# A change to a kernel

A Trainium2 kernel in raw Bass. Each change is traced through the code before it is run; then its result is given, and at the end why.

## The inputs

From the reference program:

~~~python
D_MODEL = 1024
BATCH = 1
SEQ = 1024
DEPTH = 2
DEC_BATCH = 8
DEC_SEQ = 8
PAST_LEN = 2048
PAGE_SIZE = 128
HEAD_DIM = 64
N_MIXERS = 4
GROUP_WIDTH = D_MODEL // N_MIXERS
N_HEADS_A = GROUP_WIDTH // HEAD_DIM
C_CONV = GROUP_WIDTH
CONV_WIDTH = 31
N_HEADS_C = GROUP_WIDTH // HEAD_DIM
N_BRANCH = 3
CMP_BLOCK = 32
SEL_BLOCK = 64
N_SELECT = 16
WINDOW = 512
N_GROUPS_D = GROUP_WIDTH // HEAD_DIM
CHUNK = 128
D_FF = 4 * D_MODEL
Q_BLOCK = 128
ROPE_THETA = 10000.0
EPS = 1e-6
FORCED_SCORE = 1e4
FORGET_BIAS = 4.0
SPLIT_SIZES = (GROUP_WIDTH, GROUP_WIDTH, GROUP_WIDTH, N_HEADS_A,
               2 * C_CONV,
               GROUP_WIDTH, 2 * N_BRANCH * HEAD_DIM, N_BRANCH * N_HEADS_C,
               GROUP_WIDTH, GROUP_WIDTH)
IN_WIDTH = sum(SPLIT_SIZES)
SPLIT_IDX = tuple(int(i) for i in np.cumsum(SPLIT_SIZES)[:-1])
kernel_name = 'hybrid_fox_conformer_nsa_gmlp_step'
~~~

The reference program's inputs, by name, type and shape:

~~~text
x_prompt: float32 [1, 1024, 1024]
x_sample: float32 [8, 8, 1024]
cache_fox_kv: float32 [2, 160, 128, 2, 4, 64]
cache_fox_logf: float32 [2, 160, 128, 4]
cache_nsa_kv: float32 [2, 160, 128, 4, 64]
state_nsa_win: float32 [2, 8, 512, 2, 64]
state_conv: float32 [2, 8, 30, 256]
page_table: int32 [8, 16]
norm1_g: float32 [2, 1024]
w_in: float32 [2, 1024, 2448]
fox_bf: float32 [2, 4]
fox_qn_g: float32 [2, 64]
fox_kn_g: float32 [2, 64]
conv_w: float32 [2, 31, 256]
conv_b: float32 [2, 256]
conv_ln_g: float32 [2, 256]
conv_ln_b: float32 [2, 256]
nsa_qn_g: float32 [2, 64]
nsa_kn_g: float32 [2, 3, 64]
nsa_pe: float32 [2, 2, 32, 64]
nsa_phi_k: float32 [2, 2048, 64]
nsa_phi_v: float32 [2, 2048, 64]
gmlp_ln_g: float32 [2, 256]
gmlp_ln_b: float32 [2, 256]
gmlp_ws: float32 [2, 4, 128, 128]
gmlp_bs: float32 [2, 4, 128]
gnorm_g: float32 [2, 4, 256]
w_out: float32 [2, 1024, 1024]
norm2_g: float32 [2, 1024]
w_ff1: float32 [2, 1024, 4096]
w_ff2: float32 [2, 4096, 1024]
~~~

## The kernel

This version passes the check below. Parts that the changes do not touch are left out, as marked.

~~~python
from contextlib import ExitStack
import numpy as np
import concourse.bass as bass
from concourse import mybir
F32 = mybir.dt.float32
BF16 = mybir.dt.bfloat16
I32 = mybir.dt.int32
ALU = mybir.AluOpType
ACT = mybir.ActivationFunctionType
AX = mybir.AxisListType.X
DM = 1024
SEQ = 1024
# ... lines 13 to 18 left out
NH = 4
# ... lines 20 to 28 left out
P = 128
NS = NB * NT
ROWS = SEQ + NS
QT = SEQ // P
KD = DM // P
# ... lines 34 to 49 left out
def shape_constants():
# ... lines 51 to 66 left out
    half = HD // 2
# ... lines 68 to 91 left out
    at, cols, off = {}, [], 0
# ... lines 93 to 97 left out
    return at, np.concatenate(cols, axis=1)
# ... lines 99 to 103 left out
        self.arena, self.at, self.end = arena, start, end
    def take(self, cols, dtype=F32, **shape):
# ... lines 106 to 117 left out
        self.eng, self.sem, self.n = eng, sem, 0
    def next(self):
        self.n += 1
        return self.n
# ... lines 122 to 124 left out
def build_step(nc, A, O, layers=DEPTH, stop=99):
    ctx = ExitStack()
    with ctx, nc.allow_non_contiguous_dma(reason="columns of a few elements in small tables"):
        arena = ctx.enter_context(nc.sbuf_tensor("arena", [P, ARENA_W], F32))
        PS = ctx.enter_context(nc.psum_tensor("PS", [P, 4096], F32))
        def bank(n, cols=512, dtype=F32):
            return PS[:, n * 512:n * 512 + cols]
# ... lines 132 to 142 left out
        x_s = scratch("x_s", (P, KD * ROWS))
# ... lines 144 to 151 left out
        ident, ones, triu = C("ident"), C("ones"), C("triu")
# ... lines 153 to 159 left out
        XT = fixed.take(KD * ROWS, k=KD, n=ROWS)
# ... lines 161 to 172 left out
        CTR = t1.take(CPP * P, c=CPP, n=P)
# ... lines 174 to 179 stand in the diff
        lo.at = t1.at
# ... lines 181 to 208 left out
        WMT = lo.take(4 * P, g=4, n=P)
        WM8T = lo.take(4 * NS, g=4, n=NS)
# ... lines 211 to 223 left out
        SQA = GLw[:, 0:ROWS]
# ... lines 225 to 352 left out
        def sem(name):
            return ctx.enter_context(nc.semaphore(name))
        phase_names = []
        S = {}
        def names(text):
            for n in text.split():
                S[n] = sem(n)
                phase_names.append(n)
        all_in = sem("all_in")
        go = {n: sem(f"go_{n}") for n in ("pe", "act", "dve", "sp")}
# ... lines 363 to 368 stand in the diff
        loaded_once = sem("loaded_once")
# ... lines 370 to 380 stand in the diff
        assert last_sem - first_sem == len(phase_names) - 1, (first_sem, last_sem)
        KINDS = ("fox", "sel", "win")
        UNITS = [(h, kind, QT - 1 - p if kind == "fox" else p) for h in range(NH) for p in range(QT) for kind in KINDS]
        NU = len(UNITS)
        UH_ = NU // NH
# ... lines 386 to 421 left out
        def done(key):
            return GROUP_AT[key] + 1
# ... lines 424 to 426 left out
        def group_bank(key, cols=512):
# ... lines 428 to 433 left out
        def over_tiles(e, step, chain=None, between=None):
            def peeled(t, k, m):
                step(t, k, m)
                if between and t in between:
                    between[t]()
            peeled(0, 0, 0)
            peeled(1, 1, 0)
            with e.Fori(0, 2) as i:
                if chain:
                    chain.restart()
                step(2 * i + 2, 0, i + 1)
                step(2 * i + 3, 1, i + 1)
            if chain:
                chain.restart()
            if between and 5 in between:
                between[5]()
            peeled(6, 0, 3)
            peeled(7, 1, 3)
            peeled(8, 0, 4)
        SUMS_OF = {2: [(1, 0), (1, 1)], 3: [(1, 2), (2, 0)], 4: [(2, 1), (2, 2)], 5: [(3, 0), (3, 1)], 6: [(3, 2)]}
        SUMS = [x for t in sorted(SUMS_OF) for x in SUMS_OF[t]]
        HALF_TAPS = [(0, j) for j in range(22)]
        for j in range(CW):
            HALF_TAPS += [(1, j)] + [(0, 22 + j)] * (j < CW - 22)
        TAPS_GLU, TAPS_FIRST, TAPS_TILE = 22, 18, (4, 3, 4)
# ... lines 459 to 475 left out
        DOWN_AT = (KD + 16, KD + 40)
        def pair_of(n):
            return n // 2 - 1
        def each_tile(step):
            for t in range(QT + 1):
                step(t, t % 2, t // 2)
        @block.sync
        def _(sp):
# ... lines 484 to 491 left out
            def row_in(t, k, m):
                if isinstance(t, int):
# ... lines 494 to 497 left out
                if not (isinstance(t, int) and t < 2):
                    sp.wait_ge(S["row_T"], t - 1)
                sp.dma_start(XS[k][0:rows, :], src).then_inc(S[f"row_in{k}"], 16)
            def gates_in(f, layer):
                for half in range(2):
                    n = (2 * half + f) * P
# ... lines 504 to 506 left out
                sp.dma_start(G1, A["norm1_g"][layer].rearrange("o (k p) -> p (o k)", p=P)).then_inc(g1_in, 16)
# ... lines 508 to 513 stand in the diff
                    return A[name][bass.ds(l, 1)]
                sp.dma_start(CS[0:4 * (CW - 1), :, :],
                    w("state_conv").rearrange("o (g b) r n -> (o b r) g n", g=2)).then_inc(S["ct_in"], 16)
                def spread(dst, src, name="gains"):
# ... lines 518 to 527 left out
                sp.dma_start(BS, w("gmlp_bs").rearrange("o g t -> t (o g)")).then_inc(S["gains"], 16)
                for b in range(NB):
                    sp.dma_start(BS8[b * NT:(b + 1) * NT, :], w("gmlp_bs")[:, :, 0:NT].rearrange("o g t -> t (o g)")).then_inc(S["gains"], 16)
                for c in range(2):
                    sp.dma_start(CWT[:, c, :], w("conv_w")[:, :, c * P:(c + 1) * P].rearrange("o j p -> p (o j)")).then_inc(S["gains"], 16)
                sp.dma_start(CB, w("conv_b").rearrange("o (c p) -> p (o c)", p=P)).then_inc(S["gains"], 16)
                sp.dma_start(GCB, w("gnorm_g")[:, 1, :].rearrange("o (c p) -> p (o c)", p=P)).then_inc(S["gains"], 16)
                sp.dma_start(CLG, w("conv_ln_g").rearrange("o (c p) -> p (o c)", p=P)).then_inc(S["gains"], 16)
                sp.dma_start(CLB, w("conv_ln_b").rearrange("o (c p) -> p (o c)", p=P)).then_inc(S["gains"], 16)
# ... lines 537 to 550 stand in the diff
                sp.dma_start(O["nsa_win_s"][bass.ds(l, 1), :, 0:WIN - NT], w("state_nsa_win")[:, :, NT:WIN]).then_inc(S["old_out"], 16)
                sp.dma_start(O["conv_s"][bass.ds(l, 1), :, 0:CW - 1 - NT], w("state_conv")[:, :, NT:CW - 1]).then_inc(S["old_out"], 16)
                def store_tile(t, k):
                    s = f"st{k}"
                    sp.wait_ge(S["fin"], t + 1)
                    if isinstance(t, int) and t == QT:
# ... lines 557 to 600 left out
                def head_in(h):
                    def rows_of(x, width):
                        return x[0:SEQ, h, 0:width].rearrange("(t p) d -> p t d", p=P)
                    k = h % 2
                    sp.dma_start(QN, rows_of(qc_s, HD)).then_inc(S["head_in"], 16)
                    sp.dma_start(QF, rows_of(qa_s, AUG)).then_inc(S["head_in"], 16)
                    sp.dma_start(KF, rows_of(ka_s, AUG)).then_inc(S["head_in"], 16)
                    sp.dma_start(VF[k], rows_of(va_s, HD)).then_inc(S["head_in"], 16)
# ... lines 609 to 622 left out
                def sparse_in(b):
                    row = slice(SEQ + b * NT, SEQ + (b + 1) * NT)
                    for j in range(NPG):
                        sp.dma_start(SLP[:, j, :].rearrange("p (s d) -> p s d", s=2),
                                     A["cache_nsa_kv"][bass.ds(l, 1), page_of(b, j), :, 2:4, :]
                                     .rearrange("o a p s d -> (o a p) s d")).then_inc(S["sl_in"], 16)
                    sp.dma_start(WNP, A["state_nsa_win"][bass.ds(l, 1), b:b + 1]
                                 .rearrange("o b (j p) s d -> p (o b j) (s d)", p=P)).then_inc(S["sl_in"], 16)
                    sp.dma_start(VN1[0:NT, 0:GW].rearrange("p (h d) -> p h d", h=NH), va_s[row]).then_inc(S["sl_in"], 16)
                    for n in range(2):
                        sp.dma_start(VN1[0:NT, GW + n * HD:GW + (n + 1) * HD], kvc_s[row, 3 + 2 * n, :]).then_inc(S["sl_in"], 16)
                def head_out(h):
                    for p in range(QT):
                        t = QT - 1 - p
                        sp.dma_start(o_s[t * P:(t + 1) * P, 0, h, :], OU[:, 3 * p, :]).then_inc(S["o_out"], 16)
                    sp.dma_start(o_s[0:SEQ, 2, h, :].rearrange("(t p) d -> p t d", p=P), ON).then_inc(S["o_out"], 16)
                def out_weights(n):
                    return w("w_out")[:, :, bass.ds(n * P, P)].rearrange("o (k p) n -> p (o k) n", p=P)
                def merge_in():
# ... lines 642 to 645 left out
                    sp.wait_ge(S["o_out"], 16 * 9 * (NH - 1))
# ... lines 647 to 654 left out
                sp.wait_ge(S["pt_T"], done(("q", 0, 5)))
                head_in(1)
                for u in range(NU):
                    b, o = divmod(u - FIRST, EVERY)
                    if u == 9:
                        sp.wait_ge(S["rank_ready"], 1)
                        sp.dma_start(sel_s.rearrange("b t c k -> (b t) (c k)"), RKP[0:NS].rearrange("p c s k -> p (c s k)")).then_inc(S["rank_out"], 16)
                        sp.wait_ge(*evacuated(GROUP_AT["co",]))
                        for g in range(2):
                            sp.dma_start(oc_s[4 * g:4 * g + 4].rearrange("b r d -> (b r) d"), OCS[:, g, :]).then_inc(S["rank_out"], 16)
                        sp.wait_ge(S["rank_out"], 48)
                        for c in range(4):
# ... lines 667 to 672 stand in the diff
                    if u == FIRST + EVERY * (NB - 1):
                        merge_in()
                    if u % UH_ == 3 and u > UH_:
# ... lines 676 to 684 stand in the diff
                        sp.dma_start(YB, y_s.rearrange("p (c n) -> p c n", c=2)).then_inc(S["yb_in"], 16)
                        for k in range(2):
                            sp.dma_start(WFO[k], out_weights(k)).then_inc(S["wo_in"], 16)
                for g, x in enumerate((OH, OC)):
                    sp.wait_ge(S["oc_ready"], g + 1)
                    sp.dma_start(of_s[g], x[0:32]).then_inc(S["os_out"], 16)
                sp.wait_ge(S["os_out"], 32)
# ... lines 692 to 711 left out
                sp.dma_start(XT.rearrange("p k n -> p (k n)"), x_s).then_inc(S["x_in"], 16)
# ... lines 713 to 715 left out
                for h in range(2):
# ... lines 717 to 722 left out
                    def down_block(n, k):
                        sp.wait_ge(S["w_lo"], n + DOWN_AT[h] + 1)
                        sp.dma_start(WF[k], w("w_ff2")[:, h * (DFF // 2):(h + 1) * (DFF // 2), bass.ds(n * P, P)]
                            .rearrange("o (k p) n -> p (o k) n", p=P)).then_inc(S[f"w_in{k}"], 16)
                    for k in range(2):
                        down_block(k, k)
                    if h:
                        sp.wait_ge(S["g_mm"], DOWN_AT[1] + 2)
                        after = bass.ds(l * -1 + (DEPTH - 1), 1)
# ... lines 732 to 740 stand in the diff
                if isinstance(t, int):
# ... lines 742 to 746 left out
            over_tiles(sp, row_out)
# ... lines 748 to 753 stand in the diff
        def _(pe):
            mm, tr = nc.tensor.matmul, nc.tensor.transpose
            def rows_of(t):
                return NS if isinstance(t, int) and t == QT else P
            pe.wait_ge(loaded_once, 304)
            def row_T(t, k, m):
                r = rows_of(t)
                pe.wait_ge(S[f"row_in{k}"], 16 * (m + 1))
                if not (isinstance(t, int) and t < 2):
                    pe.wait_ge(S["row_ev"], t - 1)
                for j in range(KD):
                    at = (2 * k + j // 4) * 512 + (j % 4) * P
                    last = tr(PS[:, at:at + r], XS[k][0:r, j * P:(j + 1) * P], ident[0:r, 0:r])
# ... lines 767 to 769 left out
            def sum_squares(src):
                for a, n, at in zip(STARTS, WIDTHS, SUMS_AT):
                    last = mm(PS[:, at:at + n], ones, src[:, a:a + n], start=True, stop=True)
                last.then_inc(S["sq_summed"], 1)
# ... lines 774 to 782 left out
            with pe.Fori(0, layers) as l:
                def state_T():
                    pe.wait_ge(S["ct_in"], 16)
                    n = NB // 2 * (CW - 1)
                    for g in range(2):
                        for c in range(2):
                            at = 3072 + (2 * g + c) * n
                            last = tr(PS[:, at:at + n], CS[0:n, g, c * P:(c + 1) * P], ident[0:n, 0:n])
                    last.then_inc(S["ct_T"], 1)
# ... lines 792 to 800 stand in the diff
                        for k in range(KD):
                            if f == 0 and s == 0:
                                pe.wait_ge(S["xn_ready"], k + 1)
                            for a, n in zip(STARTS, WIDTHS):
# ... lines 805 to 820 stand in the diff
                    pe.wait_ge(S["lf_ready"], t + 1)
                    if t:
                        pe.wait_ge(S["fin"], t)
                    if t < QT:
                        pe.wait_ge(S["raw_ev"], 2 * (2 * t + 3) if t < QT - 1 else 2 * PIECES + 1)
                        tr(bank(4, P), RN[k][:, NH:NH + 2, :].rearrange("p g d -> p (g d)"), ident).then_inc(S["cp_T"], 1)
                    tri, wm = (triu, WMT) if r == P else (C("btriu"), WM8T)
# ... lines 828 to 833 left out
                def piece_T(p):
# ... lines 835 to 841 left out
                    for c in range(CPP):
                        at = (4, 7)[c // 4] * 512 + c % 4 * P
                        last = tr(PS[:, at:at + P], RAW[p % 2][:, c, 0:P], ident)
                        if c % 4 == 3:
                            last.then_inc(S["raw_T"], 1)
                def piece_mm(p):
# ... lines 848 to 853 stand in the diff
                        for r in (slice(0, HD), slice(HD, P)):
# ... lines 855 to 857 left out
                def channel_sums(t):
                    for i, x in enumerate(SUMS_OF.get(t, [])):
                        n, c = x
                        if n == 1:
                            pe.wait_ge(S["conv_done"], len(HALF_TAPS))
# ... lines 863 to 865 left out
                        for h in range(2):
                            last = mm(bank((7, 4)[i], WIDTHS[c]), ones, src[:, h, :], start=h == 0, stop=h == 1)
                        last.then_inc(S["y_mm"], 1)
# ... lines 869 to 880 stand in the diff
                            piece_mm(2 * t)
# ... lines 882 to 889 left out
                        elif t == QT and c == 1:
# ... lines 891 to 894 left out
                            tr(bank(4, BLK), PE2[0:BLK, :], ident[0:BLK, 0:BLK]).then_inc(S["raw_T"], 1)
# ... lines 896 to 1217 left out
            def row_out(t, k, m):
                r = rows_of(t)
                pe.wait_ge(S["row_cp"], t + 1)
                if not (isinstance(t, int) and t < 2):
                    pe.wait_ge(S["row_ev"], t - 1)
# ... lines 1223 to 1226 left out
            over_tiles(pe, row_out)
        @block.scalar
        def _(act):
            run = nc.scalar.activation
            def rows_of(t):
                return NS if isinstance(t, int) and t == QT else P
            def cols(t):
                return bass.ds(t * P, rows_of(t)) if not isinstance(t, int) else slice(t * P, t * P + rows_of(t))
            def row_ev(t, k, m):
                r = rows_of(t)
                act.wait_ge(S["row_T"], t + 1)
                for g in range(2):
                    last = run(XT[:, 4 * g:4 * g + 4, cols(t)],
# ... lines 1240 to 1253 stand in the diff
                run(x, x, ACT.Sqrt).then_inc(S["col_rstd"], 1)
            def split_weights(k, blocks, n, pair, src=WF):
# ... lines 1256 to 1258 left out
                run(WH[k][:, 0:blocks, :], src[k][:, 0:blocks, :], ACT.Copy).then_inc(S["w_hi"], 1)
            with act.Fori(0, layers) as l:
# ... lines 1261 to 1263 left out
                root(RST, 1)
                act.wait_ge(S["ct_T"], 1)
                n = NB // 2 * (CW - 1)
                for g in range(2):
                    for c in range(2):
                        at = 3072 + (2 * g + c) * n
                        last = run(GLS[:, c, 4 * g:4 * g + 4, 0:CW - 1],
                                   PS[:, at:at + n].rearrange("p (b r) -> p b r", r=CW - 1), ACT.Copy)
                last.then_inc(S["ct_ev"], 1)
# ... lines 1273 to 1283 stand in the diff
                        run(CTR[:, 4 * n:4 * n + 4, :], bank((4, 7)[n]).rearrange("p (c n) -> p c n", c=4), ACT.Copy).then_inc(S["raw_ev"], 1)
                def compressed_in(t):
                    act.wait_ge(S["cp_T"], t + 1)
                    run(XNT[:, t, 0:P], bank(4, P), ACT.Copy).then_inc(S["cp_ev"], 1)
# ... lines 1288 to 1292 left out
                def channel_gates(t):
                    for x in SUMS_OF.get(t, []):
                        if x[0] == 1:
                            act.wait_ge(S["y_ce"], count_of(lambda y: y[0] == 1, x))
                            run(YQ[x[1]], rows_in(Yc, x[1]), ACT.Square).then_inc(S["y_sq"], 1)
                        elif x[0] == 2:
# ... lines 1299 to 1301 left out
                            run(YQ[x[1]], rows_in(Yc, x[1]), ACT.Square).then_inc(S["y_sq"], 1)
                def z_out(t, k, m):
                    r = rows_of(t)
# ... lines 1305 to 1308 left out
                    def out(c, dst, first, width, func=ACT.Copy):
# ... lines 1310 to 1312 left out
                    out(0, SQ[0:r, 0:512], 0, 512, ACT.Square)
                    if t >= 2:
                        act.wait_ge(S[f"st{k}"], 176 * m)
# ... lines 1316 to 1321 stand in the diff
                        act.wait_ge(S["raw_T"], 2 * PIECES + 1)
                        run(XNT[:, :, P:P + BLK], bank(4, BLK).unsqueeze(1).to_broadcast([P, KD, BLK]), ACT.Copy).then_inc(S["raw_ev"], 1)
                    out(2, Z[0:r, 764:1164], 0, 400)
                    out(2, SQ[0:r, 764:1152], 0, 388, ACT.Square)
# ... lines 1326 to 1341 left out
                run(CPO[0:NS, GW:2 * GW], PS[0:NS, 3840:3840 + GW], ACT.Copy).then_inc(S["tail_ev"], 1)
# ... lines 1343 to 1345 left out
                def group_out(key):
                    if EVAC_BY[GROUP_AT[key]] != "ACT":
                        return
                    act.wait_ge(S["pt_T"], GROUP_AT[key] + 1)
                    what = key[0]
                    if what == "kv":
                        n = key[1]
                        run((KST, KWT)[n // 2][0:HD, (n % 2) * 512:(n % 2 + 1) * 512], group_bank(key)[0:HD, :],
                            ACT.Copy).then_inc(S["pt_evA"], 1)
                    elif what == "q":
                        h, n = key[1:]
                        dst, r = ((QNT, HD), (QFT, AUG), (KFT, AUG))[n // 2]
                        if n >= 2:
                            act.wait_ge(S["pad_ready"], n // 2)
                        run(dst[h % 2][0:r, (n % 2) * 512:(n % 2 + 1) * 512], group_bank(key)[0:r, :],
                            ACT.Copy).then_inc(S["pt_evA"], 1)
# ... lines 1362 to 1503 left out
            def row_out(t, k, m):
# ... lines 1505 to 1509 left out
                run(XS[k][0:r, 512:1024], PS[0:r, 1024 * k + 512:1024 * k + 1024], ACT.Copy).then_inc(S["row_ev"], 1)
            over_tiles(act, row_out)
        @block.vector
        def _(dve):
            V = nc.vector
            def rows_of(t):
                return NS if isinstance(t, int) and t == QT else P
            def cols(t):
                return bass.ds(t * P, rows_of(t)) if not isinstance(t, int) else slice(t * P, t * P + rows_of(t))
# ... lines 1519 to 1523 left out
            V.tensor_copy(rows, block_rows).then_inc(S["dve_done"], 1)
# ... lines 1525 to 1529 left out
            V.tensor_copy(quads, piece_rows[:, 0:4]).then_inc(S["dve_done"], 1)
# ... lines 1531 to 1538 left out
            def add_square(n, total, parts, times=0):
                if n == 0:
                    return
                dve.wait_ge(S["sq_ready"], KD * times + n + 1)
# ... lines 1543 to 1550 stand in the diff
                if meanwhile:
                    meanwhile()
# ... lines 1553 to 1556 left out
            def row_mean(rst):
                dve.wait_ge(S["sq_summed"], 1)
# ... lines 1559 to 1569 left out
            with dve.Fori(0, layers) as l:
                chain = Chain(dve, S["dve_done"])
                dve.wait_ge(g1_in, 16 * l + 16)
                for k in range(KD):
                    V.tensor_scalar(XNT[:, k, :], XT[:, k, :], G1[:, k:k + 1], None, ALU.mult).then_inc(S["xn_ready"], 1)
                row_mean(RST)
                row_inverse(RST)
                for t in range(QT + 1):
                    r = P if t < QT else NS
                    V.tensor_tensor(GV[0:r, 0:r], RST[0:r, t * P:t * P + r], ident[0:r, 0:r], ALU.mult).then_inc(S["dve_done"], 1)
                    dve.wait_ge(S["dve_done"], chain.next())
                    V.reduce_sum(RSC[0:r, t:t + 1], GV[0:r, 0:r], AX).then_inc(S["dve_done"], 1)
# ... lines 1582 to 1584 left out
                def conv(half):
                    c, j = half
                    if j:
                        dve.wait_ge(S["conv_done"], TAP_AT[c, j - 1])
                    for y, x in ((Yc[:, c, 0:SEQ], GL[:, c, j:j + SEQ]),
                                 (Yc[:, c, SEQ:].rearrange("p (b t) -> p b t", b=NB), GLS[:, c, :, j:j + NT])):
                        if j == 0:
                            last = V.tensor_scalar(y, x, CWT[:, c, j:j + 1], CB[:, c:c + 1], ALU.mult, ALU.add)
                        else:
                            last = V.scalar_tensor_tensor(y, x, CWT[:, c, j:j + 1], y, ALU.mult, ALU.add)
                    last.then_inc(S["conv_done"], 1)
                for f in range(2):
# ... lines 1597 to 1610 stand in the diff
                                    SG[:, SEQ:ROWS].rearrange("p (b t) -> p b t", b=NB), ALU.mult)
                    V.tensor_tensor(SGL[:, f, :], GV[:, SEQ:ROWS], SG[:, SEQ:ROWS], ALU.mult).then_inc(S["glu_done"], 1)
                dve.wait_ge(S["wm_in"], 1040)
# ... lines 1614 to 1621 stand in the diff
                V.memset(GN10[:, 5:10:2, :], 1.0)
                V.memset(CARRY, 0.0)
                V.tensor_scalar(GQK[:, 0, :], GQK[:, 0, :], HD ** -0.5, None, ALU.mult)
                V.tensor_scalar(GN10[:, 0:NH, :], GN10[:, 0:NH, :], HD ** -0.5, None, ALU.mult).then_inc(S["dve_done"], 1)
                dve.wait_ge(S["dve_done"], chain.next())
                def norm_rows(t, k, m):
                    r = rows_of(t)
                    bf = lambda x, shape: x.to_broadcast(shape)
                    dve.wait_ge(S["z_ev"], 8 * t + 3)
                    if not (isinstance(t, int) and t < 2):
                        dve.wait_ge(S[f"st{k}"], 176 * m)
                    x, na, lf = EX[0:r, 36:40], EX[0:r, 32:36], LF[k][0:r, :]
                    V.tensor_tensor(x, VB[k][0:r, 256:260], BFB[0:r, :], ALU.add).then_inc(S["dve_done"], 1)
                    dve.wait_ge(S["dve_done"], chain.next())
                    V.tensor_scalar(na, x, -1.0, None, ALU.mult).then_inc(S["dve_done"], 1)
                    dve.wait_ge(S["dve_done"], chain.next())
                    V.tensor_tensor(na, x, na, ALU.min).then_inc(S["na_ready"], 1)
                    V.tensor_scalar(x, x, 0.0, None, ALU.min).then_inc(S["dve_done"], 1)
# ... lines 1640 to 1651 left out
                    V.tensor_scalar(SS18[0:r, 18:19], BN2[0:r, 1:2], float(HD), None, ALU.mult).then_inc(S["dve_done"], 1)
# ... lines 1653 to 1663 left out
                    V.tensor_tensor(t10, z10, bf(SS18[0:r, 8:18].unsqueeze(2), [r, 10, HD]), ALU.mult).then_inc(S["dve_done"], 1)
                    dve.wait_ge(S["dve_done"], chain.next())
                    V.tensor_tensor(t10, t10, GN10[0:r], ALU.mult).then_inc(S["dve_done"], 1)
# ... lines 1667 to 1674 left out
                        V.tensor_tensor(sn4[:, :, s, :], v4[:, :, 1 - s, :], sin, ALU.mult).then_inc(S["dve_done"], 1)
                        dve.wait_ge(S["dve_done"], chain.next())
                    V.tensor_tensor(rn4[:, :, 0, :], ca4[:, :, 0, :], sn4[:, :, 0, :], ALU.subtract)
                    V.tensor_tensor(rn4[:, :, 1, :], ca4[:, :, 1, :], sn4[:, :, 1, :], ALU.add).then_inc(S["dve_done"], 1)
                    dve.wait_ge(S["dve_done"], chain.next())
                    V.tensor_copy(RN[k][0:r, 5:10:2, :], z10[:, 5:10:2, :]).then_inc(S["dve_done"], 1)
                    dve.wait_ge(S["dve_done"], chain.next())
                    dve.wait_ge(S["ex_ready"], 2 * t + 1)
                    V.tensor_scalar(EX[0:r, 0:12], EX[0:r, 0:12], 1.0, None, ALU.add).then_inc(S["dve_done"], 1)
# ... lines 1684 to 1688 left out
                    V.tensor_scalar(s1, e, 2.0, None, ALU.add).then_inc(S["dve_done"], 1)
# ... lines 1690 to 1692 left out
                    V.tensor_tensor(s1, s1, e, ALU.mult).then_inc(S["dve_done"], 1)
                    dve.wait_ge(S["dve_done"], chain.next())
                    V.tensor_tensor(s2, s1, s1, ALU.mult).then_inc(S["dve_done"], 1)
                    dve.wait_ge(S["dve_done"], chain.next())
                    V.tensor_scalar(q, s2, 1.0 / 15, None, ALU.mult).then_inc(S["dve_done"], 1)
                    dve.wait_ge(S["dve_done"], chain.next())
                    for n in (13, 11, 9, 7, 5, 3):
                        V.scalar_tensor_tensor(q, q, 1.0 / n, s2, ALU.add, ALU.mult).then_inc(S["dve_done"], 1)
                        dve.wait_ge(S["dve_done"], chain.next())
                    V.scalar_tensor_tensor(q, q, 1.0, s1, ALU.add, ALU.mult).then_inc(S["dve_done"], 1)
                    dve.wait_ge(S["dve_done"], chain.next())
                    V.scalar_tensor_tensor(lf, q, -2.0, x, ALU.mult, ALU.add).then_inc(S["dve_done"], 1)
                    dve.wait_ge(S["dve_done"], chain.next())
                    dve.sem_inc(S["z_free"], 1)
                    V.tensor_scalar(vn, vd, BN2[0:r, 0:1], SS18[0:r, 18:19], ALU.subtract, ALU.mult).then_inc(S["dve_done"], 1)
                    dve.wait_ge(S["dve_done"], chain.next())
                    V.tensor_tensor(vn, vn, LNG[0:r, 0, :], ALU.mult).then_inc(S["dve_done"], 1)
# ... lines 1710 to 1717 left out
                        V.tensor_tensor(fq, sums, CARRY, ALU.add).then_inc(S["dve_done"], 1)
# ... lines 1719 to 1721 left out
                        V.tensor_copy(fq, sums).then_inc(S["dve_done"], 1)
# ... lines 1723 to 1778 left out
                V.tensor_copy(BN2[:, 0:1], new[:, 0, 4:5]).then_inc(S["dve_done"], 1)
# ... lines 1780 to 1837 left out
                        V.tensor_tensor(SC, SC, SC8.unsqueeze(2).to_broadcast([P, QT, NPB]), ALU.subtract).then_inc(S["cs_ready"], 1)
# ... lines 1839 to 1848 left out
                        V.tensor_copy(PTR[u % 2][:, a * P:a * P + w4], group_bank(key, w4)).then_inc(S["pt_evD"], 1)
# ... lines 1850 to 1861 left out
                    V.tensor_scalar(SC8, SC8, 1e-30, None, ALU.max).then_inc(S["dve_done"], 1)
# ... lines 1863 to 1865 left out
                    V.tensor_tensor(SC, SC, SC8.unsqueeze(2).to_broadcast([P, QT, NPB]), ALU.mult).then_inc(S["cp_ready"], 1)
# ... lines 1867 to 1873 left out
                    V.tensor_scalar(ri, RS[k][:, v:v + 8], 1e-30, None, ALU.max).then_inc(S["dve_done"], 1)
# ... lines 1875 to 1877 left out
                    V.tensor_tensor(ri, ri, GU[k].rearrange("p t c -> p (t c)")[:, v:v + 8], ALU.mult).then_inc(S["dve_done"], 1)
# ... lines 1879 to 1889 left out
                    V.tensor_tensor(ON, ON, ou[:, :, 1, :], ALU.add).then_inc(S["dve_done"], 1)
                    dve.wait_ge(S["dve_done"], chain.next())
                    out = ON if h < NH - 1 else OA[:, 0:QT, 1, (NH - 1) * HD:]
                    V.tensor_tensor(out, ON, ou[:, :, 2, :], ALU.add).then_inc(S["o_ready"], 1)
# ... lines 1894 to 1917 left out
                        V.tensor_tensor(PC, s4, PC4[:, 0:2].unsqueeze(2).to_broadcast([P, 2, NCB]), ALU.subtract).then_inc(S["pt_evD"], 1)
# ... lines 1919 to 1923 left out
                        V.tensor_tensor(PC, PC, PC4[:, 2:4].unsqueeze(2).to_broadcast([P, 2, NCB]), ALU.mult).then_inc(S["sm_ready"], 1)
                    elif what == "ci":
                        step(V.reduce_sum(IMP[0:NS, 0:NSB - 1], group_bank(key)[0:NS, 0:NCB].rearrange("p (j s) -> p j s", s=2), AX))
                        V.tensor_copy(PTCs[0:NCB], group_bank(key)[0:NCB, NCB:NCB + 2 * P].rearrange("p (g n) -> p g n", g=2)).then_inc(S["pt_evD"], 1)
                    elif what == "co":
                        V.tensor_copy(OCS, group_bank(key, 2 * HD).rearrange("p (g d) -> p g d", g=2)).then_inc(S["pt_evD"], 1)
# ... lines 1930 to 1941 left out
                        step(V.tensor_tensor(EQ[0:NS], EQ[0:NS], C("before", NS).rearrange("p (j i) -> p j i", j=NSB), ALU.mult))
# ... lines 1943 to 1985 left out
                        V.tensor_copy(OM[:, 1:3, b, :], out[:, GW:GW + P].rearrange("p (g d) -> p g d", g=2)).then_inc(S["pt_evD"], 1)
# ... lines 1987 to 2000 left out
                        V.tensor_tensor(by_chunk(d), by_chunk(m), wide(n), ALU.add).then_inc(S["pt_evD"], 1)
# ... lines 2002 to 2011 left out
                        V.tensor_tensor(by_chunk(d), by_chunk(d), wide(n), ALU.mult).then_inc(S["wt_ready"], 1)
                    elif what == "mw":
                        w = group_bank(key, 24).rearrange("p (g b) -> p g b", g=3)
                        V.tensor_tensor(OM, OM, w.unsqueeze(3).to_broadcast([P, 3, NB, HD]), ALU.mult).then_inc(S["pt_evD"], 1)
# ... lines 2016 to 2018 left out
                            V.tensor_copy(OH[0:32], out).then_inc(S["pt_evD"], 1)
# ... lines 2020 to 2154 left out
            def row_cp(t, k, m):
# ... lines 2156 to 2158 left out
                V.tensor_copy(XO[k][:, :, 0:r], XT[:, :, cols(t)]).then_inc(S["row_cp"], 1)
            over_tiles(dve, row_cp)
        @block.gpsimd
        def _(pool):
            G = nc.gpsimd
            def release(first, last, entry, ways, stored=None):
                pool.drain()
                if stored is not None:
                    pool.wait_ge(S["os_out"], stored)
                    pool.sem_inc(S["os_stored"], 1)
# ... lines 2169 to 2171 left out
                for s in ways.values():
                    pool.sem_inc(s, 1)
# ... lines 2174 to 2180 left out
            with pool.Fori(0, layers) as l:
                def raw_in(p):
# ... lines 2183 to 2192 stand in the diff
                                         bass.IndirectOffsetOnAxis(block_rows[:, b:b + 1], 0)).then_inc(lfp_in, 16)
# ... lines 2194 to 2210 left out
                for n in range(4):
                    G.memset(PADDED[HD:P, n * 2 * SEQ:(n + 1) * 2 * SEQ], 0.0).then_inc(S["pad_ready"], 1)
                pool.wait_ge(S["pad_ready"], 4)
                fox_in(1)
                def fox_landed(b):
                    pool.wait_ge(fox_in_sem[b % 2], 64 * l + 16 * (b // 2 + 1))
                    pool.sem_inc(S["fox_ready"], 1)
                def later(b):
                    if b:
                        pool.wait_ge(S["pt_T"], done(("ds", b - 1, 3)))
# ... lines 2221 to 2227 left out
                for b in range(1, NB):
                    later(b)
                    fox_landed(b)
                    if b < NB - 1:
                        pool.wait_ge(S["pt_T"], done(("pv", b - 1)))
# ... lines 2233 to 2279 left out
~~~

## The check

Each version is built for the chip and then run in the instruction-level simulator with its race detector on. The run must end, and the outputs must be finite and agree with the reference within bounds. A version can fail by a data race, a semaphore race, a deadlock, NaN or inf, wrong values, a read of memory that it has not written, or a refusal by the build. The simulator fills memory that was never written with NaN and refuses most reads of bytes that still belong to an earlier tile.

## Change 1, to the kernel above

~~~diff
--- before.py
+++ after.py
@@ -174,6 +174,7 @@
         g1 = Layout(arena, glu_at + NB * NPG * NH, t1.at)
         SQ2 = g1.take(2 * ROWS, k=2, n=ROWS)
         SG, RST = SQ2[:, 0, :], SQ2[:, 1, :]
+        SQT = [SQ2[:, n, 0:KD * P].rearrange("p (k n) -> p k n", k=KD) for n in range(2)]
         GV = g1.take(ROWS)
         WMr = g1.take(4 * P, g=4, n=P)
         WM8r = g1.take(4 * NS, g=4, n=NS)
@@ -363,6 +364,7 @@
         lfp_in = sem("lfp_in")
         requests_in = sem("requests_in")
         g1_in = sem("g1_in")
+        x_out = sem("x_out")
         wg_in = [sem(f"wg_in{f}") for f in range(2)]
         raw_in_sem = [sem(f"raw_in{k}") for k in range(2)]
         fox_in_sem = [sem(f"fox_in{k}") for k in range(2)]
@@ -370,11 +372,11 @@
         quad_out = sem("quad_out")
         names("act_done dve_done")
         names("col_inv col_mean col_rstd row_mean row_rstd row_in0 row_in1 row_T row_ev row_out0 row_out1 row_cp")
-        names("sq_ready sq_added sq_summed xn_ready w_tok gains glu_mm glu_in glu_sig glu_done")
+        names("sq_ready sq_added sq_summed xn_ready xt_free w_tok gains glu_mm glu_ev glu_in glu_sig glu_done")
         names("ct_in ct_T ct_ev wm_in wm_raw wm_T wm_ev")
         names("raw_T raw_ev phi_in pe_in cp_T cp_ev kvc_mm conv_done y_mm y_ms y_rt y_ce y_sq y_no y_sg y_si y_fin z_mm z_ev z_free na_ready ex_ready lf_ready small_mm fin st0 st1 tail_T tail_ev tail_out y_out old_out")
         names("tot_ready lat_mm lat_ready suf_ready fl_ready")
-        names("x_out x_in head_in gate_in kv4_in fox_ready sl_in snb_in rank_ready rank_out q_in aux_in ocb_in os_out oc_ready sm_ready ce2 dmx dex ee_ready wt_ready vb_ready s_mm nm_ready p_ready pt_T pt_evA pt_evD pv_mm o_done cs_ready ce_ready cp_ready o_ready o_out pad_ready")
+        names("x_in head_in gate_in kv4_in fox_ready sl_in snb_in rank_ready rank_out q_in aux_in ocb_in os_out oc_ready sm_ready ce2 dmx dex ee_ready wt_ready vb_ready s_mm nm_ready p_ready pt_T pt_evA pt_evD pv_mm o_done cs_ready ce_ready cp_ready o_ready o_out pad_ready")
         names("od_in oh_in gn_in yb_in wo_in od_norm sq_in ss_ready h3_sq oa_hi u_hi oa_ready oa_T oa_ev y_hi")
         names("g2_in xh_ready xl_ready w_in0 w_in1 w_hi w_lo g_mm g_ev u_ready")
         first_sem, last_sem = S[phase_names[0]].num, S[phase_names[-1]].num
@@ -508,6 +510,11 @@
             first = slice(0, 1)
             over_tiles(sp, row_in, between={5: lambda: (norm_in(first), gates_in(0, first))})
             gates_in(1, first)
+            def store_residual(n):
+                sp.dma_start(x_s[:, n * ROWS:(n + 1) * ROWS], XT[:, n, :]).then_inc(x_out, 16)
+            sp.wait_ge(S["row_ev"], QT + 1)
+            for n in range(KD):
+                store_residual(n)
             arrive(sp, "sp")
             with sp.Fori(0, layers) as l:
                 def w(name):
@@ -537,14 +544,11 @@
                 for a, b in ((0, 512), (512, C_GLU), (C_GLU, 1156), (1156, 1424), (1424, TOKW)):
                     src = a if a < C_GLU else a - C_GLU + C_NSA
                     sp.dma_start(Wt[:, :, a:b], w("w_in")[:, :, src:src + b - a].rearrange("o (k p) n -> p (o k) n", p=P)).then_inc(S["w_tok"], 16)
-                sp.wait_ge(S["xn_ready"], KD)
-                sp.dma_start(x_s, XT.rearrange("p k n -> p (k n)")).then_inc(S["x_out"], 16)
                 sp.dma_start(WMr, w("gmlp_ws").rearrange("o g t s -> t (o g) s")).then_inc(S["wm_in"], 16)
                 for b in range(NB):
                     for c in range(NB):
                         sp.dma_start(WM8r[b * NT:(b + 1) * NT, :, c * NT:(c + 1) * NT],
                             w("gmlp_ws")[:, :, 0:NT, 0:NT].rearrange("o g t s -> t (o g) s")).then_inc(S["wm_in"], 16)
-                sp.wait_ge(S["x_out"], 16)
                 sp.dma_start(PHI[0:HD], w("nsa_phi_k").rearrange("o (c d) e -> d (o c) e", d=HD)).then_inc(S["phi_in"], 16)
                 sp.dma_start(PHI[HD:P], w("nsa_phi_v").rearrange("o (c d) e -> d (o c) e", d=HD)).then_inc(S["phi_in"], 16)
                 sp.dma_start(PE2[0:BLK, :].rearrange("p (s d) -> p s d", s=2), w("nsa_pe").rearrange("o s c d -> c (o s) d")).then_inc(S["pe_in"], 16)
@@ -667,6 +671,11 @@
                             for h in range(NH):
                                 r = 32 * c + h * NT
                                 sp.dma_start(SNB[r:r + NT], sel_s[:, :, c, :].rearrange("b t k -> t b k")).then_inc(S["snb_in"], 16)
+                    if u % UH_ == 2 and UH_ < u < (NH - 1) * UH_:
+                        h = u // UH_ - 1
+                        sp.wait_ge(S["pv_mm"], (h + 1) * UH_)
+                        sp.wait_ge(S["pt_T"], done(("q", h + 1, 5)))
+                        head_in(h + 2)
                     if 1 <= b < NB and o == 0:
                         sp.wait_ge(S["pt_T"], done(("pv", b - 1)))
                         sparse_in(b)
@@ -676,9 +685,6 @@
                         h = u // UH_ - 1
                         sp.wait_ge(S["o_ready"], h + 1)
                         head_out(h)
-                        if h + 2 < NH:
-                            sp.wait_ge(S["pt_T"], done(("q", h + 1, 5)))
-                            head_in(h + 2)
                     if u == LAST:
                         sp.wait_ge(S["pt_T"], done(("pv", NB - 1)))
                         sp.dma_start(OCB[0:32], oc_s.rearrange("b r d -> r b d")).then_inc(S["ocb_in"], 16)
@@ -732,9 +738,14 @@
                         norm_in(after)
                         for f in range(2):
                             gates_in(f, after)
-                    with sp.Fori(0, KD // 2 - 1) as i:
-                        for k in range(2):
-                            down_block(2 * i + 2 + k, k)
+                    for n in range(2, KD):
+                        down_block(n, n % 2)
+                        if h:
+                            sp.wait_ge(S["g_ev"], DOWN_AT[1] + n + 1)
+                            store_residual(n - 2)
+                for n in range(KD - 2, KD):
+                    sp.wait_ge(S["g_ev"], DOWN_AT[1] + n + 3)
+                    store_residual(n)
                 arrive(sp, "sp")
             def row_out(t, k, m):
                 sp.wait_ge(S["row_ev"], t + 1)
@@ -748,6 +759,7 @@
             for f in range(2):
                 sp.wait_ge(wg_in[f], 32 * (layers + 1))
             sp.wait_ge(g1_in, 16 * (layers + 1))
+            sp.wait_ge(x_out, 128 * (layers + 1))
             sp.wait_ge(S["row_out0"], 16 * 5)
             sp.wait_ge(S["row_out1"], 16 * 4)
         @block.tensor
@@ -792,9 +804,9 @@
                 sum_squares(SQA)
                 for f in range(2):
                     pe.wait_ge(wg_in[f], 32 * l + 32)
-                    if f:
-                        pe.wait_ge(S["glu_done"], 1)
                     for s in range(2):
+                        if f:
+                            pe.wait_ge(S[("glu_ev", "glu_in")[s]], 1)
                         if f == 0 and s == 1:
                             pe.wait_ge(S["col_mean"], 1)
                             state_T()
@@ -805,16 +817,16 @@
                                 last = mm(PS[:, 1536 * s + a:1536 * s + a + n],
                                           Wg[:, k, (2 * s + f) * P:(2 * s + f + 1) * P],
                                           XNT[:, k, a:a + n], start=k == 0, stop=k == KD - 1)
-                    last.then_inc(S["glu_mm"], 1)
-                pe.wait_ge(S["wm_raw"], 2)
-                for g in range(4):
-                    last = tr(PS[:, 3584 + g * P:3584 + (g + 1) * P], WMr[:, g, :], ident)
-                last.then_inc(S["wm_T"], 1)
-                pe.wait_ge(S["glu_done"], 2)
-                for g in range(4):
-                    last = tr(PS[0:NS, g * NS:(g + 1) * NS], WM8r[0:NS, g, :], ident[0:NS, 0:NS])
-                last.then_inc(S["wm_T"], 1)
-                pe.wait_ge(S["wm_ev"], 2)
+                        last.then_inc(S["glu_mm"], 1)
+                def mixing_T():
+                    pe.wait_ge(S["wm_raw"], 2)
+                    for g in range(4):
+                        last = tr(bank(5)[:, g * P:(g + 1) * P], WMr[:, g, :], ident)
+                    last.then_inc(S["wm_T"], 1)
+                    pe.wait_ge(S["ct_ev"], 1)
+                    for g in range(4):
+                        last = tr(bank(6)[0:NS, g * NS:(g + 1) * NS], WM8r[0:NS, g, :], ident[0:NS, 0:NS])
+                    last.then_inc(S["wm_T"], 1)
                 pe.wait_ge(S["w_tok"], 80)
                 def small(t, k):
                     r = rows_of(t)
@@ -848,6 +860,7 @@
                     g, part = divmod(p, PIECES // 4)
                     if p == 0:
                         pe.wait_ge(S["phi_in"], 32)
+                        pe.wait_ge(S["wm_ev"], 2)
                     for c in range(CPP):
                         if c % 4 == 0:
                             pe.wait_ge(S["raw_ev"], 2 * p + c // 4 + 1)
@@ -869,12 +882,17 @@
                 def z_step(t, k, m):
                     r = rows_of(t)
                     for c, (a, b) in enumerate(CHUNKS):
+                        if t == 0 and c in (0, 3):
+                            pe.wait_ge(S["glu_in" if c else "glu_ev"], 2)
                         if t:
                             pe.wait_ge(S["z_ev"], 8 * (t - 1) + (2, 5, 7, 8)[c])
                         for j in range(KD):
                             last = mm(PS[0:r, c * 512:c * 512 + b - a], XNT[:, j, t * P:t * P + r], Wt[:, j, a:b],
                                       start=j == 0, stop=j == KD - 1)
                         last.then_inc(S["z_mm"], 1)
+                        if t == 0 and c == 1:
+                            pe.wait_ge(S["glu_in"], 2)
+                            mixing_T()
                         if t < QT and c == 1:
                             piece_T(2 * t)
                         elif t < QT and c == 2:
@@ -1240,14 +1258,15 @@
                                PS[:, (2 * k + g) * 512:(2 * k + g + 1) * 512].rearrange("p (j n) -> p j n", j=4)[:, :, 0:r],
                                ACT.Copy)
                 last.then_inc(S["row_ev"], 1)
-            over_tiles(act, row_ev)
+                act.wait_ge(S["row_ev"], t + 1)
+                if not (isinstance(t, int) and t < 2):
+                    act.wait_ge(S["sq_added"], t - 1)
+                run(SQT[k][:, :, 0:r], XT[:, :, cols(t)], ACT.Square).then_inc(S["sq_ready"], 1)
+            each_tile(row_ev)
             def square(n, total, parts, times=0):
                 if n >= 3:
                     act.wait_ge(S["sq_added"], (KD - 1) * times + n - 2)
                 run(parts[n % 2] if n else total, XT[:, n, :], ACT.Square).then_inc(S["sq_ready"], 1)
-            act.wait_ge(S["row_ev"], QT + 1)
-            for n in range(KD):
-                square(n, SQA, (SG, RST))
             arrive(act, "act")
             def root(x, n):
                 act.wait_ge(S["col_mean"], n)
@@ -1273,11 +1292,12 @@
                 for f in range(2):
                     act.wait_ge(S["glu_in"], f + 1)
                     run(SG, SG, ACT.Sigmoid).then_inc(S["glu_sig"], 1)
-                act.wait_ge(S["wm_T"], 1)
-                run(WMT, PS[:, 3584:4096].rearrange("p (g n) -> p g n", g=4), ACT.Copy).then_inc(S["wm_ev"], 1)
-                act.wait_ge(S["wm_T"], 2)
-                run(WM8T[0:NS], PS[0:NS, 0:4 * NS].rearrange("p (g n) -> p g n", g=4), ACT.Copy).then_inc(S["wm_ev"], 1)
                 act.wait_ge(S["glu_done"], 2)
+                def mixing_in():
+                    act.wait_ge(S["wm_T"], 1)
+                    run(WMT, bank(5).rearrange("p (g n) -> p g n", g=4), ACT.Copy).then_inc(S["wm_ev"], 1)
+                    act.wait_ge(S["wm_T"], 2)
+                    run(WM8T[0:NS], bank(6, 4 * NS)[0:NS].rearrange("p (g n) -> p g n", g=4), ACT.Copy).then_inc(S["wm_ev"], 1)
                 def piece_out(p):
                     for n in range(2):
                         act.wait_ge(S["raw_T"], 2 * p + n + 1)
@@ -1316,6 +1336,8 @@
                     out(1, VB[k][0:r, :], 0, 260)
                     out(1, Z[0:r, 512:764], 260, 252)
                     out(1, SQ[0:r, 512:764], 260, 252, ACT.Square)
+                    if t == 0:
+                        mixing_in()
                     if t < QT:
                         piece_out(2 * t)
                     else:
@@ -1543,8 +1565,10 @@
                 if n >= 2:
                     dve.wait_ge(S["sq_added"], (KD - 1) * times + n - 1)
                 V.tensor_tensor(total, total, parts[n % 2], ALU.add).then_inc(S["sq_added"], 1)
-            for n in range(KD):
-                add_square(n, SQA, (SG, RST))
+            def row_squares(t, k, m):
+                dve.wait_ge(S["sq_ready"], t + 1)
+                V.reduce_sum(SQA[:, cols(t)], SQT[k][:, :, 0:rows_of(t)].rearrange("p k n -> p n k"), AX).then_inc(S["sq_added"], 1)
+            each_tile(row_squares)
             arrive(dve, "dve")
             def rstd(out, sums, count, which, n, meanwhile=None):
                 V.tensor_scalar(out, sums, 1.0 / count, EPS, ALU.mult, ALU.add).then_inc(S[f"{which}_mean"], 1)
@@ -1597,14 +1621,18 @@
                     if f:
                         dve.wait_ge(S["gains"], 432)
                         dve.wait_ge(S["ct_ev"], 1)
-                        dve.wait_ge(S["x_out"], 16)
+                        dve.wait_ge(S["xt_free"], 1)
                         dve.wait_ge(S["glu_done"], 1)
-                        for half in HALF_TAPS[:TAPS_GLU]:
+                        for half in HALF_TAPS[:TAPS_GLU - 6]:
                             conv(half)
-                    dve.wait_ge(S["glu_mm"], f + 1)
+                    dve.wait_ge(S["glu_mm"], 2 * f + 1)
+                    V.tensor_tensor(GV, PS[:, 0:ROWS], RST, ALU.mult).then_inc(S["glu_ev"], 1)
+                    if f:
+                        for half in HALF_TAPS[TAPS_GLU - 6:TAPS_GLU]:
+                            conv(half)
+                    dve.wait_ge(S["glu_mm"], 2 * f + 2)
                     V.tensor_tensor(SG, PS[:, 1536:1536 + ROWS], RST, ALU.mult).then_inc(S["glu_in"], 1)
-                    V.tensor_tensor(GV, PS[:, 0:ROWS], RST, ALU.mult).then_inc(S["dve_done"], 1)
-                    dve.wait_ge(S["dve_done"], chain.next())
+                    dve.wait_ge(S["glu_ev"], f + 1)
                     dve.wait_ge(S["glu_sig"], f + 1)
                     V.tensor_tensor(GL[:, f, CW - 1:], GV[:, 0:SEQ], SG[:, 0:SEQ], ALU.mult)
                     V.tensor_tensor(GLS[:, f, :, CW - 1:], GV[:, SEQ:ROWS].rearrange("p (b t) -> p b t", b=NB),
@@ -1614,8 +1642,7 @@
                 V.tensor_tensor(WMr, WMr, C("tril").unsqueeze(1).to_broadcast([P, 4, P]), ALU.mult).then_inc(S["wm_raw"], 1)
                 V.tensor_tensor(WM8r[0:NS], WM8r[0:NS], C("btril", NS).unsqueeze(1).to_broadcast([NS, 4, NS]),
                                 ALU.mult).then_inc(S["wm_raw"], 1)
-                dve.wait_ge(S["glu_mm"], 2)
-                dve.wait_ge(S["wm_T"], 2)
+                dve.wait_ge(S["glu_mm"], 4)
                 for x in ZA:
                     V.memset(x[:, 0:NH, HD + 1:HD + 2], 1.0)
                     V.memset(x[:, NH:2 * NH, HD:HD + 1], 1.0)
@@ -2183,10 +2210,10 @@
                     G.indirect_dma_start(RAW[p % 2].rearrange("p c n -> p (c n)"), None,
                                          A["cache_nsa_kv"].rearrange("l n (q r) c d -> (l n q) (r c d)", r=CPP),
                                          bass.IndirectOffsetOnAxis(piece_rows[:, p:p + 1], 0)).then_inc(raw_in_sem[p % 2], 16)
-                pool.wait_ge(S["x_out"], 16)
+                pool.wait_ge(S["xt_free"], 1)
                 raw_in(0)
                 raw_in(1)
-                pool.wait_ge(S["glu_mm"], 2)
+                pool.wait_ge(S["glu_mm"], 4)
                 for b in range(NB):
                     G.indirect_dma_start(LF2[:, b * NPG:(b + 1) * NPG, :].rearrange("p n h -> p (n h)"), None,
                                          A["cache_fox_logf"].rearrange("l n (q r) h -> (l n q) (r h)", r=NPG),
~~~

### Trace

**Step 1, the hunks in order.**
- Layout: `SQT`, two `[P, KD, P]` views over `SQ2` (hence over `SG` and `RST`).
- Semaphores: `x_out` leaves the phase list and becomes a one-time semaphore. `xt_free` and `glu_ev` join `names(...)`.
- SP before the loop: `store_residual(n)`, eight stores of XT to `x_s`, each adding 16 to `x_out`.
- SP in the layer: the wait for `xn_ready`, the whole-XT store and the wait `S["x_out"], 16` go.
- SP heads: `head_in(h + 2)` moves from position 3 to position 2, behind `pv_mm`.
- SP end of layer: the down-projection loop is unrolled, and residual blocks are stored after `g_ev`. A final `x_out` wait is added.
- PE: GLU waits per half, `glu_mm` counts 4, the mixing transposes move to banks 5 and 6 inside `z_step`, and `piece_mm` waits for `wm_ev`.
- ACT: the row squares are fused into `row_ev`; `mixing_in` is called in `z_out`.
- DVE: `row_squares`, `glu_ev`, waits on `xt_free`, split taps.
- Pool: waits on `xt_free`, and `glu_mm` 4.

**Step 2, SQT size and turn-taking.** With NS = 64 and SEQ = 1024, ROWS = 1088, while a view needs KD * P = 8 * 128 = 1024 columns of its row, so it fits. ACT writes `SQT[k]` at t = 0 and t = 1 unguarded. At t = 2 it waits for `sq_added` 1, which is the reduce of tile 0, the previous user of `SQT[0]`. At t = 5 the wait is 4, covering tile 3. At t = 8 it is 7, covering tile 6. The reader waits for `sq_ready` t + 1. ACT reads the XT columns after `act.wait_ge(S["row_ev"], t + 1)`, so the copies that wrote them have completed. Nine reduces fill SQA columns 0 to 1087, the last over 64 rows. Both squares and reduces use integer t, because `each_tile` is unrolled. This closes.

**Step 3, the first residual store.** SP waits for `row_ev` 9 before eight stores of `XT[:, n, :]`. All of XT has been written by then. In layer l the expected total before reuse of XT is 128 * (l + 1). The closing wait of 128 * (layers + 1) is 384 for two layers: 128 initially plus 128 per layer. The total agrees.

**Step 4, GLU at f = 0.** PE s = 0 writes columns 0 to 1087 (banks 0 to 2) and `glu_mm` becomes 1. DVE waits for 2 * 0 + 1 = 1, writes GV and raises `glu_ev` to 1. PE s = 1 writes columns 1536 to 2623 (banks 3 to 5) and `glu_mm` becomes 2. DVE writes SG, and `glu_in` becomes 1. `state_T` uses columns from 3072, bank 6, apart from these. ACT applies the sigmoid, and `glu_sig` becomes 1. DVE waits for `glu_ev` 1 before reading GV, which replaces the removed `chain.next()` together with its removed increment, so the chain count stays in step. `glu_done` becomes 1.

**Step 5, GLU at f = 1 on PE.** For s = 0, PE waits for `glu_ev` 1 and rewrites banks 0 to 2; DVE's read is complete. For s = 1, PE waits for `glu_in` 1 and rewrites banks 3 to 5. `glu_mm` reaches 3 and 4. PE needs nothing from DVE's second pass here.

**Step 6, GLU at f = 1 on DVE.** The waits are `gains` 432, `ct_ev` 1, `xt_free` 1, `glu_done` 1. Question: who raises `xt_free`? The name is new in this diff, so no unchanged line can use it: the old program had no such key in `S`. The diff's own uses are:
- its place in `names("sq_ready ... xt_free ...")`;
- `dve.wait_ge(S["xt_free"], 1)`;
- `pool.wait_ge(S["xt_free"], 1)`.

No `.then_inc(S["xt_free"], ...)` and no `sem_inc` on it appears. The SP hunk that used to provide the signal, through `.then_inc(S["x_out"], 16)`, has three removals and no additions; its sizes, 14 to 11, agree with that. `store_residual` raises only `x_out`.

Could a generic increment reach it? `release` has `for s in ways.values(): pool.sem_inc(s, 1)`, and `ways` is a parameter. The callers are left out, but `go` is the printed set of per-engine start semaphores and the phase semaphores must start a layer at 0 for waits such as `S["ct_in"], 16` to mean anything. No printed line feeds `xt_free` there.

**Step 7, consequences.** DVE stops in layer 0 at `xt_free` before its first tap. `glu_ev` stays at 1, `glu_in` at 1 and `glu_done` at 1. PE goes past `w_tok` to `z_step`, t = 0, c = 0, and waits for `glu_ev` 2. ACT waits for `glu_in` 2. Pool waits for `xt_free` before `raw_in(0)`. SP ends up waiting for `fin` in `store_tile`, which the stopped engines cannot reach. The layer cannot end. The Trainium skill's page on debugging hangs lists an unsatisfiable set of semaphore waits as a kernel-level cause of hangs.

**Step 8, the removed SP waits.** PHI and PE2 are now loaded with neither `xn_ready` nor `x_out` awaited. If PHI lies over XT, its load could run beside the XT stores and DVE's XT reads, since the DMA page of the Trainium skill says that DMAs through one engine are not ordered by their queue. The take of PHI is in left-out lines, so its overlap is not established. The old placement of `sp.wait_ge(S["x_out"], 16)` directly before PHI makes it a real suspicion, but no more than that.

**Step 9, the remaining places.** `mixing_T` at t = 0 writes bank 5 after `glu_in` 2 and bank 6 after `ct_ev` 1; ACT copies them out in `mixing_in`, and `piece_mm` p = 0 waits for `wm_ev` 2. That order holds by itself. The new `head_in` at u % UH_ == 2 fires for h = 0 and 1, loading heads 2 and 3, as the removed branch did; it waits for `pv_mm` and the last transposes of the head before. In the last layer half, `store_residual(n - 2)` at n = 2 waits for `g_ev` DOWN_AT[1] + 3 and the tail at n = 6 for DOWN_AT[1] + 9: one spacing of 3, with n' + 3 for block n'. These are consistent, and unreached in any case.

**Step 10, weighing.** The wait on `xt_free` with no increment stops the first layer on every schedule. A race between PHI and XT is possible and would be met earlier, but rests on an unprinted layout. The forecast is that DVE and Pool wait for ever on `xt_free`, and the other engines behind them.

Verdict before the run: it deadlocks (chance of passing: 3 in 100).

### Result

The version failed with a data race.

~~~text
RaceCondition: Single-core race (core 0)
WRITE(arena) without proper synchronization with prior op READ(arena) that updates x_out to 96, but this WRITE only waited on x_out >= 0. Both are SDMA packets (numbered per (queue, engine) ring, over the whole run, in the order their producers registered them): prior is packets on HWDGE queue of SP (qSPDynamicHW) engines 0,1,2,3,4,5,6,7,8,9,10,11,12,13,14,15 (#39 on engine 0); current is packets on HWDGE queue of SP (qSPDynamicHW) engines 0,1,2,3,4,5,6,7,8,9,10,11,12,13,14,15 (#140 on engine 0): the two DMAs spray these bytes over their engines differently (or the simulator does not know whic [cut]
Prior Instruction I-123 :  SP DMACopy out=[dt.float32@x_s_set+5440:[[8704, 128], [1, 1088]]] in=[dt.float32@arena_set+9352:[[53108, 128], [1, 1088]]] queue=qSPDynamicHW mode=Copy oob_is_err=True cce_op=AluOpType.bypass single_packet=False ant_dge_precooked=True  update:S[x_out]+=16
Current Instruction I-306 :  SP DMACopy out=[dt.float32@arena_set+10184:[[53108, 64], [64, 32], [1, 64]], R64[SP_bcreg0_lo:SP_bcreg0_hi]] in=[dt.float32@in_nsa_phi_k_set:R[SP_tmp_304][[64, 64], [4096, 32], [1, 64]], R64[SP_bcreg0_lo:SP_bcreg0_hi]] queue=qSPDynamicHW mode=Copy oob_is_err=True cce_op=AluOpType.bypass single_packet=False ant_dge_precooked=False  update:S[phi_in]+=16
~~~

## Trying a fix

Step 8 suspected this pair and step 6 found the missing signal. I-123 is `store_residual(5)`: 5440 is 5 * 1088, and `x_out` 96 is six stores. XT therefore starts at arena column 9352 - 5440 = 3912 and ends at 12616. I-306 loads PHI at 10184 to 12232, inside XT, having waited for `x_out` 0; the message is cut in its remark on engine spreading. The change removed both `xn_ready` and `x_out` waits ahead of PHI and left `xt_free` with no increment. A repair must make SP wait for DVE's reads and all 128 * (l + 1) counts, then raise `xt_free` once for DVE and Pool. SP issues the stores and PHI, so the old place of the `xn_ready` wait serves all three users.

~~~diff
--- before.py
+++ after.py
@@ -545,4 +545,7 @@
                     src = a if a < C_GLU else a - C_GLU + C_NSA
                     sp.dma_start(Wt[:, :, a:b], w("w_in")[:, :, src:src + b - a].rearrange("o (k p) n -> p (o k) n", p=P)).then_inc(S["w_tok"], 16)
+                sp.wait_ge(S["xn_ready"], KD)
+                sp.wait_ge(x_out, 128 * l + 128)
+                sp.sem_inc(S["xt_free"], 1)
                 sp.dma_start(WMr, w("gmlp_ws").rearrange("o g t s -> t (o g) s")).then_inc(S["wm_in"], 16)
                 for b in range(NB):
~~~

PHI now follows every residual store and DVE's XT reads, and DVE and Pool get their one `xt_free` per layer. The stores were issued before the wait, so no cycle arises: counts are 128, 256 and finally 384. The main risks were hidden until now: whether `g_ev` reaches DOWN_AT[1] + 10, and whether dropping DVE's `wm_T` wait exposes WMr. Both rest on left-out lines, but a pass is likelier than not. Chance of passing: 81 in 100.

The patched version passed the check.

The run confirms that the patched version passes the whole check, not on a chip; no run tested the `xn_ready` wait or the `sem_inc` alone. The patch cures the fault. It holds the WMr and WM8r loads for the stores as well, where the old code held them only for `xn_ready`; placing the `x_out` wait and the `sem_inc` directly before PHI would keep that overlap; that placing was not run. The forecast's two risks were guesses at left-out lines, and the pass shows neither.

## Why change 1 failed

The rule is on the DMA page of the Trainium skill: the full completion semaphore is the ordering that a kernel has between DMAs, and nothing else orders them across the 16 engines. On one ring a later write does come after an earlier packet's read, but these transfers may be spread over the engines differently. Before the change, `sp.wait_ge(S["x_out"], 16)` directly before PHI protected XT. A chip could store PHI bytes in `x_s`; how likely that is was not run.

For `xt_free` the rule is that a wait needs an increment which some engine can reach. The old `S["x_out"]` had one on the whole-XT store.

The trace in hindsight. Step 10 went wrong: it set the race aside because it "rests on an unprinted layout" and forecast the hang. Yet it also said the race "would be met earlier". The deleted `sp.wait_ge(S["x_out"], 16)` stood directly before the PHI load, with the loads of WMr and WM8r let through ahead of it. That was strong evidence that PHI, or a load behind it, lies over XT, and SP reaches PHI without needing `xt_free`.

Step 8's suspicion was right, but the rule it cited is broader than the case: on one engine's queue a later write does come after an earlier read. It is the lack of order across the engines that leaves this pair open.

Steps 6 and 7 hold as far as the printed lines go: none of them raises `xt_free` in the failing version, and the callers of `release` are left out. The run stopped at the race, so the hang itself was not run. The patched version raises `xt_free` once per layer.

To carry over. When a change deletes a wait that stands directly before a DMA load, take the wait's place as evidence that the load, or one behind it, overwrites bytes that the awaited DMA still uses, and look for a replacement. Rank a race that an engine reaches on its way above a hang further on.
